# A change to a kernel

A Trainium2 kernel in Tile for eight cores. Each change is traced through the code before it is run; then its result is given, and at the end why.

## The inputs

From the reference program:

~~~python
D_MODEL = 1024
BATCH = 1
SEQ = 256
DEPTH = 1
CHUNK = 64
N_META = 16
META_PAD = CHUNK - N_META
DN_HEADS = 4
DN_DK = 128
DN_DV = 128
DN_QK = DN_HEADS * DN_DK
DN_VW = DN_HEADS * DN_DV
SHORT_CONV = 4
CONV_CH = 512
CONV_WIDTH = 31
IN_SIZES = (DN_QK, DN_QK, DN_VW, DN_HEADS, DN_HEADS, DN_VW, 2 * CONV_CH)
IN_COLS = int(sum(IN_SIZES))
IN_SPLITS = [int(i) for i in np.cumsum(IN_SIZES)[:-1]]
N_EXPERTS = 32
TOP_K = 4
D_FF = 1024
SWIGLU_LIMIT = 7.0
SWIGLU_ALPHA = 1.702
MOE_BLOCK = 256
EPS = 1e-6
kernel_name = "hybrid_deltanet_conformer_moe_block"
_drawn_inputs = setup_float32
def setup_float32(seed: int = 0) -> dict:
    key = jax.random.key(0)
    ks = jax.random.split(key, 32)
    f32 = jnp.float32
    nrm = lambda k, shape, scale: jax.random.normal(k, shape, f32) * scale
    gain = lambda k, shape: 1.0 + 0.02 * jax.random.normal(k, shape, f32)
    L = DEPTH
    dt0 = jnp.exp(jax.random.uniform(ks[5], (L, DN_HEADS), f32, np.log(1e-3), np.log(1e-1)))
    return {
        'x': nrm(ks[0], (BATCH, SEQ, D_MODEL), 1.0),
        'meta_tokens': nrm(ks[1], (N_META, D_MODEL), 1.0),
        'norm_mix_g': gain(ks[2], (L, D_MODEL)),
        'w_in': nrm(ks[3], (L, D_MODEL, IN_COLS), D_MODEL ** -0.5),
        'conv_qkv_w': nrm(ks[4], (L, SHORT_CONV, 2 * DN_QK + DN_VW), SHORT_CONV ** -0.5),
        'a_log': jnp.log(jax.random.uniform(ks[6], (L, DN_HEADS), f32, 1.0, 16.0)),
        'dt_bias': dt0 + jnp.log(-jnp.expm1(-dt0)),
        'dn_norm_g': gain(ks[7], (L, DN_DV)),
        'w_dn_out': nrm(ks[8], (L, DN_VW, D_MODEL), DN_VW ** -0.5),
        'b_glu': nrm(ks[9], (L, 2 * CONV_CH), 0.02),
        'conv_dw_w': nrm(ks[10], (L, CONV_WIDTH, CONV_CH), CONV_WIDTH ** -0.5),
        'conv_dw_b': nrm(ks[11], (L, CONV_CH), 0.02),
        'conv_ln_g': gain(ks[12], (L, CONV_CH)),
        'conv_ln_b': nrm(ks[13], (L, CONV_CH), 0.02),
        'w_conv_out': nrm(ks[14], (L, CONV_CH, D_MODEL), CONV_CH ** -0.5),
        'b_conv_out': nrm(ks[15], (L, D_MODEL), 0.02),
        'w_merge': nrm(ks[16], (L, D_MODEL, 2 * D_MODEL), D_MODEL ** -0.5),
        'b_merge': nrm(ks[17], (L, 2 * D_MODEL), 0.02),
        'w_out': nrm(ks[18], (L, D_MODEL, D_MODEL), D_MODEL ** -0.5),
        'norm_ffn_g': gain(ks[19], (L, D_MODEL)),
        'w_router': nrm(ks[20], (L, D_MODEL, N_EXPERTS), D_MODEL ** -0.5),
        'b_router': nrm(ks[21], (L, N_EXPERTS), 0.01),
        'w_gate_up': nrm(ks[22], (L, N_EXPERTS, D_MODEL, 2 * D_FF), D_MODEL ** -0.5),
        'b_gate_up': nrm(ks[23], (L, N_EXPERTS, 2 * D_FF), 0.02),
        'w_down': nrm(ks[24], (L, N_EXPERTS, D_FF, D_MODEL), D_FF ** -0.5),
        'b_down': nrm(ks[25], (L, N_EXPERTS, D_MODEL), 0.02),
        'final_norm_g': gain(ks[26], (D_MODEL,)),
    }
def setup_float32(seed=0):
    import zlib
    import numpy as np
    out = dict(_drawn_inputs(seed))
    spreads = {}
    factors = {'dn_norm_g': 4.301,
     'b_glu': 3.033,
     'conv_ln_g': 2.762,
     'conv_ln_b': 3.141,
     'b_merge': 5.569,
     'b_router': 2.792,
     'b_gate_up': 5.457,
     'b_down': 6.285,
     'final_norm_g': 7.873,
     'b_conv_out': 6.085}
    for name, (base, spread) in spreads.items():
        noise = np.random.default_rng([zlib.crc32(name.encode()), seed]).standard_normal(out[name].shape)
        drawn = base * np.exp(spread * noise) if base else spread * noise
        out[name] = __import__('jax').numpy.asarray(drawn.astype(out[name].dtype))
    for name, factor in factors.items():
        out[name] = (out[name] * factor).astype(out[name].dtype)
    return out
def setup_inputs():
    return {k: jnp.asarray(v).astype(jnp.bfloat16) for k, v in setup_float32(0).items()}
~~~

## The kernel

This version passes the check below. Parts that the changes do not touch are left out, as marked.

~~~python
from concourse import mybir
import concourse.bass as bass
BF = mybir.dt.bfloat16
F16 = mybir.dt.float16
F32 = mybir.dt.float32
U32 = mybir.dt.uint32
A = mybir.ActivationFunctionType
OP = mybir.AluOpType
EX = ("core_a", "core_b", "hbm")
HEAD = ("core_a", "core_b")
GROUPS = [list(range(8))]
NSYNC = mybir.DependencyInfo(mybir.DependencyClass.NoSync, mybir.DependencyReason.DATA)
SYNC = mybir.DependencyInfo(mybir.DependencyClass.Sync, mybir.DependencyReason.DATA)
DEPTH_DMA = 3
CAP = 64
def input_shard_spec():
    return {
        "w_gate_up": (None, EX, None, None),
        "b_gate_up": (None, EX, None),
        "w_down": (None, EX, None, None),
        "b_down": (None, EX, None),
        "w_dn_out": (None, None, EX),
        "w_conv_out": (None, None, EX),
        "b_conv_out": (None, EX),
        "w_out": (None, EX, None),
        "conv_dw_w": (None, None, EX),
        "conv_dw_b": (None, EX),
        "conv_ln_g": (None, EX),
        "conv_ln_b": (None, EX),
        "a_log": (None, HEAD),
        "dt_bias": (None, HEAD),
    }
def kernel(tc, ins, outs):
    nc = tc.nc
    V, S, T, PL = nc.vector, nc.scalar, nc.tensor, nc.gpsimd
    PSUM = bass.MemoryType.PSUM
    nc.allow_low_precision(reason="bf16 working precision").__enter__()
    nc.allow_non_contiguous_dma(reason="column slices").__enter__()
    pid = nc.partition_id()
    head = (pid >> 1).with_bounds(min_val=0, max_val=3)
    half = (pid & 1).with_bounds(min_val=0, max_val=1)
    from contextlib import ExitStack
    st = ExitStack()
    pp = st.enter_context(tc.tile_pool(name="pp", bufs=1))
    we = st.enter_context(tc.tile_pool(name="we", bufs=2))
    evp = st.enter_context(tc.tile_pool(name="evp", bufs=2))
    ps = st.enter_context(tc.tile_pool(name="ps", bufs=4, space=PSUM))
    cnt = [0]
    def psum(tag="ps", dt=F32, w=None):
        cnt[0] += 1
        w = w or (512 if dt == F32 else 1024)
        return ps.tile([128, w], dt, name=f"ps{cnt[0]}", tag=tag)
    def mk(pool, shape, dt, name, **k):
        return pool.tile(shape, dt, name=name, **k)
    pm = tc.tile_pool(name="pm", bufs=1)
    pmx = pm.__enter__()
    p1 = tc.tile_pool(name="p1", bufs=1)
    p1x = p1.__enter__()
    xt = mk(p1x, [128, 2, 1024], BF, "xt")
    xm = mk(p1x, [16, 1024], BF, "xm")
    xsrc = ins["x"][0].rearrange("(t p) d -> p t d", p=128)
    nc.sync.dma_start(xt[:, 0], xsrc[:, 0])
    nc.sync.dma_start(xt[:, 1], xsrc[:, 1])
    nc.sync.dma_start(xm[:], ins["meta_tokens"][:, :])
    wi = ins["w_in"][0].rearrange("(k p) f -> p k f", p=128)
    wm_src = ins["w_merge"][0].rearrange("(k p) f -> p k f", p=128)
    def wslice(name, src, off, n, cols=None, tile=None, lo=0):
        t = tile if tile is not None else mk(p1x, [128, 8, n], BF, name)
        nc.sync.dma_start(t[:, :, lo:lo + n], src[:, :, bass.ds(off, n)])
        return t
    wk = wslice("wk", wi, head * 128 + 512, 128)
    wq = wslice("wq", wi, head * 128, 128)
    wab = mk(p1x, [128, 8, 8], BF, "wab")
    nc.sync.dma_start(wab[:], wi[:, :, 1536:1544])
    wv = wslice("wv", wi, head * 128 + 1024, 128)
    wu = mk(p1x, [128, 8, 128], BF, "wu")
    wslice("wu", wi, pid * 64 + 2056, 64, tile=wu)
    wslice("wu", wi, pid * 64 + 2568, 64, tile=wu, lo=64)
    wgo = wslice("wgo", wi, head * 128 + 1544, 128)
    wma = wslice("wma", wm_src, pid * 128, 128)
    wmb = wslice("wmb", wm_src, pid * 128 + 1024, 128)
    wdn = mk(pp, [128, 4, 128], BF, "wdn")
    nc.sync.dma_start(wdn[:], ins["w_dn_out"][0].rearrange("(h p) f -> p h f", p=128))
    wcv = mk(pp, [128, 8, 128], BF, "wcv")
    nc.sync.dma_start(wcv[64:128], ins["w_conv_out"][0].rearrange("(r p) f -> p r f", p=64))
    wout = mk(pp, [128, 1024], BF, "wout")
    nc.sync.dma_start(wout[:], ins["w_out"][0])
    wr = mk(pp, [128, 8, 32], BF, "wr")
    nc.sync.dma_start(wr[:], ins["w_router"][0].rearrange("(k p) e -> p k e", p=128))
    stg = mk(p1x, [128, 128], BF, "stg")
    V.memset(stg[:], 0.0)
    R_G1, R_G2, R_GF, R_DW = 0, 8, 16, 24
    R_CQ, R_CK, R_CV, R_DNG = 56, 60, 64, 68
    R_B1, R_B2, R_DWB, R_LNG, R_LNB, R_BMA, R_BMB, R_BC = 69, 70, 71, 72, 73, 74, 75, 76
    ld = nc.scalar.dma_start
    ld(stg[R_G1:R_G1 + 8], ins["norm_mix_g"][0].rearrange("(r c) -> r c", c=128))
    cw = ins["conv_qkv_w"][0]
    ld(stg[R_CK:R_CK + 4], cw[:, bass.ds(head * 128 + 512, 128)])
    ld(stg[R_CQ:R_CQ + 4], cw[:, bass.ds(head * 128, 128)])
    ld(stg[R_CV:R_CV + 4], cw[:, bass.ds(head * 128 + 1024, 128)])
    ld(stg[R_DW:R_DW + 31, 64:128], ins["conv_dw_w"][0])
    ld(stg[R_B1:R_B1 + 1, 64:128], ins["b_glu"][0:1, bass.ds(pid * 64, 64)])
    ld(stg[R_B2:R_B2 + 1, 64:128], ins["b_glu"][0:1, bass.ds(pid * 64 + 512, 64)])
    ld(stg[R_DWB:R_DWB + 1, 64:128], ins["conv_dw_b"][0:1, :])
    ld(stg[R_LNG:R_LNG + 1, 64:128], ins["conv_ln_g"][0:1, :])
    ld(stg[R_LNB:R_LNB + 1, 64:128], ins["conv_ln_b"][0:1, :])
    ld(stg[R_BMA:R_BMA + 1], ins["b_merge"][0:1, bass.ds(pid * 128, 128)])
    ld(stg[R_BMB:R_BMB + 1], ins["b_merge"][0:1, bass.ds(pid * 128 + 1024, 128)])
    ld(stg[R_BC:R_BC + 1], ins["b_conv_out"][0:1, :])
    ld(stg[R_DNG:R_DNG + 1], ins["dn_norm_g"][0:1, :])
    ld(stg[R_G2:R_G2 + 8], ins["norm_ffn_g"][0].rearrange("(r c) -> r c", c=128))
    ld(stg[R_GF:R_GF + 8], ins["final_norm_g"].rearrange("(r c) -> r c", c=128))
    ald = mk(pp, [128, 2], BF, "ald")
    ld(ald[:, 0:1], ins["a_log"][0:1, 0:1].to_broadcast([128, 1]))
    ld(ald[:, 1:2], ins["dt_bias"][0:1, 0:1].to_broadcast([128, 1]))
    brt = mk(pp, [32, 32], BF, "brt")
    ld(brt[:], ins["b_router"][0:1, :].to_broadcast([32, 32]))
    xo = mk(p1x, [32, 1024], BF, "xo")
    ld(xo[0:16], ins["x"][0, bass.ds(pid * 16, 16), :])
    ld(xo[16:32], ins["x"][0, bass.ds(pid * 16 + 128, 16), :])
    bgu = mk(pp, [128, 2048], BF, "bgu")
    bdn = mk(pp, [128, 1024], BF, "bdn")
    for e in range(4):
        ld(bgu[32 * e:32 * e + 1], ins["b_gate_up"][0, e:e + 1, :])
        ld(bdn[32 * e:32 * e + 1], ins["b_down"][0, e:e + 1, :])
    gusrc = [ins["w_gate_up"][0, e].rearrange("(k p) f -> p k f", p=128) for e in range(4)]
    dnsrc = [ins["w_down"][0, e].rearrange("(k p) f -> p k f", p=128) for e in range(4)]
    stream = []
    WG, WD = {}, {}
    def wload(tile_ap, src):
        d = nc.sync.dma_start(tile_ap, src)
        if len(stream) >= DEPTH_DMA:
            tc.add_manual_dep(d.ins, stream[-DEPTH_DMA].ins.name, SYNC, reason="pace")
        stream.append(d)
    def load_expert(e, pool):
        WG[e], WD[e] = [], []
        for k in range(8):
            t = pool.tile([128, 2048], BF, name=f"wg{e}_{k}", tag=f"wg{k}")
            wload(t[:], gusrc[e][:, k])
            WG[e].append(t)
        for k in range(4):
            t = pool.tile([128, 2, 1024], BF, name=f"wd{e}_{k}", tag=f"wd{k}")
            wload(t[:], dnsrc[e][:, 2 * k:2 * k + 2])
            WD[e] += [t[:, 0], t[:, 1]]
    load_expert(0, we)
    load_expert(1, we)
    identf = mk(pp, [128, 128], F32, "identf")
    PL.memset(identf[:], 0.0)
    PL.affine_select(out=identf[:], in_=identf[:], compare_op=OP.not_equal, fill=1.0, base=0,
                     pattern=[[-1, 128]], channel_multiplier=1)
    ident = mk(pp, [128, 128], BF, "ident")
    V.tensor_copy(ident[:], identf[:])
    identh = mk(pp, [128, 128], F16, "identh")
    V.tensor_copy(identh[:], identf[:])
    onesb = mk(pp, [128, 128], BF, "onesb")
    V.memset(onesb[:], 1.0)
    onesf = mk(pp, [128, 128], F32, "onesf")
    V.memset(onesf[:], 1.0)
    neghalf = mk(pp, [128, 8], F32, "neghalf")
    V.memset(neghalf[:], -0.5)
    cst = mk(pp, [128, 4], F32, "cst")
    V.memset(cst[:, 0:1], 1e-6)
    V.memset(cst[:, 1:2], -0.5 * 4.852030263919617)
    V.memset(cst[:, 2:3], 1.0)
    def mask(name, pool, pattern_sign, strict, dt=F16):
        m = mk(pool, [128, 128], dt, name)
        PL.memset(m[:], 1.0)
        PL.affine_select(out=m[:], in_=m[:], compare_op=OP.is_gt if strict else OP.is_ge, fill=0.0, base=0,
                         pattern=[[pattern_sign, 128]], channel_multiplier=-pattern_sign)
        return m
    mUs = mask("mUs", pmx, 1, True)
    mUi = mask("mUi", pmx, 1, False)
    mLs = mask("mLs", pmx, -1, True)
    tri = mask("tri", pp, 1, True, BF)
    onesh = mk(pmx, [128, 128], F16, "onesh")
    V.memset(onesh[:], 1.0)
    def blockmask(name, s, off):
        m = mk(pmx, [128, 128], F16, name)
        n = 128 // s
        if off == 0:
            v = m[:].rearrange("p (b c) -> p b c", c=s)
            PL.affine_select(out=v, in_=onesh[:].rearrange("p (b c) -> p b c", c=s), compare_op=OP.is_ge, fill=0.0,
                             base=0, pattern=[[-s, n], [0, s]], channel_multiplier=1)
            PL.affine_select(out=v, in_=v, compare_op=OP.is_ge, fill=0.0, base=s - 1,
                             pattern=[[s, n], [0, s]], channel_multiplier=-1)
        else:
            v = m[:].rearrange("p (b w c) -> p b w c", w=2, c=s)
            n2 = n // 2
            PL.memset(m[:], 0.0)
            PL.affine_select(out=v[:, :, 0], in_=onesh[:].rearrange("p (b w c) -> p b w c", w=2, c=s)[:, :, 0],
                             compare_op=OP.is_ge, fill=0.0, base=-s, pattern=[[-2 * s, n2], [0, s]],
                             channel_multiplier=1)
            PL.affine_select(out=v[:, :, 0], in_=v[:, :, 0], compare_op=OP.is_ge, fill=0.0, base=2 * s - 1,
                             pattern=[[2 * s, n2], [0, s]], channel_multiplier=-1)
        return m
    bd16 = blockmask("bd16", 16, 0)
    low = [blockmask(f"low{s}", s, 1) for s in (16, 32, 64)]
    iota = mk(pp, [128, 64], F32, "iota")
    PL.iota(iota[:], [[1, 64]], base=-1000, channel_multiplier=0, allow_small_or_imprecise_dtypes=True)
    iota32 = mk(pp, [32, 32], F32, "iota32")
    PL.iota(iota32[:], [[1, 32]], base=0, channel_multiplier=0, allow_small_or_imprecise_dtypes=True)
    vps = psum(dt=BF)
    T.transpose(vps[:, 0:128], stg[:], ident[:])
    vec = mk(pp, [128, 128], F32, "vec")
    V.tensor_copy(vec[:], vps[:, 0:128])
    def col(r, lo=0, hi=128):
        return vec[lo:hi, r:r + 1]
    ss = mk(pp, [128, 4], F32, "ss")
    V.memset(ss[:], 1.0)
    hn = mk(p1x, [128, 2, 1024], F16, "hn")
    hm = mk(p1x, [16, 1024], F16, "hm")
    S.activation(hn[:, 0], xt[:, 0], A.Square, accum_out=ss[:, 0:1])
    V.scalar_tensor_tensor(hn[:, 1], xt[:, 1], 1.0, xt[:, 1], op0=OP.mult, op1=OP.mult, accum_out=ss[:, 1:2])
    S.activation(hm[:], xm[:], A.Square, accum_out=ss[0:16, 2:3])
    rs = mk(pp, [128, 4], F32, "rs")
    def rsqrt_cols(dst, src, pool_exp, scale, eps):
        V.tensor_scalar(dst, src, scale, eps, op0=OP.mult, op1=OP.add)
        PL.tensor_tensor(dst, dst, pool_exp, op=OP.pow)
    rsqrt_cols(rs[:, 0:3], ss[:, 0:3], neghalf[:, 0:3], 1.0 / 1024, 1e-6)
    V.tensor_scalar(hm[:], xm[:], rs[0:16, 2:3], None, op0=OP.mult)
    for t in range(2):
        V.tensor_scalar(hn[:, t], xt[:, t], rs[:, t:t + 1], None, op0=OP.mult)
    hnT = mk(p1x, [128, 8, 272], F16, "hnT")
    for k in range(8):
        p = psum(dt=F16)
        T.transpose(p[:, 0:16], hm[:, k * 128:(k + 1) * 128], identh[0:16, 0:16])
        for t in range(2):
            T.transpose(p[:, 16 + 128 * t:144 + 128 * t], hn[:, t, k * 128:(k + 1) * 128], identh[:])
        if k % 2:
            S.activation(hnT[:, k], p[:, 0:272], A.Copy, scale=col(R_G1 + k))
        else:
            V.tensor_scalar(hnT[:, k], p[:, 0:272], col(R_G1 + k), None, op0=OP.mult)
    xTo = mk(pp, [128, 8, 32], BF, "xTo")
    pxo = psum(dt=BF)
    for k in range(8):
        T.transpose(pxo[:, 32 * k:32 * k + 32], xo[:, k * 128:(k + 1) * 128], ident[0:32, 0:32])
    V.tensor_copy(xTo[:], pxo[:, 0:256].rearrange("p (k c) -> p k c", k=8))
    def proj(w, lo=0, hi=128, c0=0, ntok=272):
        p = psum("acc")
        for k in range(8):
            T.matmul(p[lo:hi, 0:ntok], lhsT=w[:, k, c0:c0 + hi - lo], rhs=hnT[:, k, 272 - ntok:272],
                     start=(k == 0), stop=(k == 7))
        return p
    def diag(name, r):
        d = mk(p1x, [128, 4, 128], BF, name)
        for j in range(4):
            PL.tensor_scalar(d[:, j], ident[:], col(r + j), 0.0, op0=OP.mult, op1=OP.add)
        return d
    def conv4(w, dname, r, out):
        p = proj(w)
        xin = mk(p1x, [128, 275], F16, f"xin{dname}")
        V.memset(xin[:, 0:3], 0.0)
        V.tensor_copy(xin[:, 3:275], p[:, 0:272])
        d = diag(dname, r)
        c = psum()
        for j in range(4):
            T.matmul(c[:, 0:272], lhsT=d[:, j], rhs=xin[:, j:j + 272], start=(j == 0), stop=(j == 3))
        PL.memset(out[:, 0:112], 0.0)
        a = S.activation(out[:, 112:384], c[:, 0:272], A.Silu)
        return a
    p1acts = []
    ks = mk(pmx, [128, 384], F16, "ks")
    qs = mk(pmx, [128, 384], F16, "qs")
    vs = mk(pmx, [128, 384], F16, "vs")
    p1acts.append(conv4(wk, "dk", R_CK, ks))
    p1acts.append(conv4(wq, "dq", R_CQ, qs))
    wab_bc = mk(p1x, [128, 8, 2, 128], BF, "wab_bc")
    for j in range(2):
        V.tensor_copy(wab_bc[:, :, j], wab[:, :, bass.ds(head + 4 * j, 1)].to_broadcast([128, 8, 128]))
    pb = proj(wab_bc[:, :, 1])
    bet = mk(pmx, [128, 384], F32, "bet")
    PL.memset(bet[:, 0:112], 0.0)
    p1acts.append(S.activation(bet[:, 112:384], pb[:, 0:272], A.Tanh, scale=0.5))
    V.tensor_scalar(bet[:, 112:384], bet[:, 112:384], 0.5, 0.5, op0=OP.mult, op1=OP.add)
    pa = proj(wab_bc[:, :, 0])
    a_sb = mk(pmx, [128, 272], F32, "a_sb")
    V.tensor_copy(a_sb[:], pa[:, 0:272])
    p1acts.append(conv4(wv, "dv", R_CV, vs))
    u1 = proj(wu, 64, 128, 0)
    u2 = proj(wu, 64, 128, 64)
    hb2 = mk(pp, [128, 1], F32, "hb2")
    V.tensor_scalar(hb2[64:128], col(R_B2, 64), 0.5, None, op0=OP.mult)
    tg = mk(p1x, [128, 272], F32, "tg")
    p1acts.append(S.activation(tg[64:128], u2[64:128, 0:272], A.Tanh, bias=hb2[64:128], scale=0.5))
    x1 = mk(p1x, [128, 272], F32, "x1")
    V.tensor_scalar(x1[64:128], u1[64:128, 0:272], col(R_B1, 64), 0.5, op0=OP.add, op1=OP.mult)
    uin = mk(pmx, [128, 302], F16, "uin")
    V.memset(uin[64:128, 0:30], 0.0)
    V.scalar_tensor_tensor(uin[64:128, 30:302], tg[64:128], 1.0, x1[64:128], op0=OP.add, op1=OP.mult)
    gog = mk(pmx, [128, 256], F32, "gog")
    pgo = proj(wgo, ntok=256)
    p1acts.append(S.activation(gog[:], pgo[:, 0:256], A.Silu))
    V.tensor_scalar(gog[:], gog[:], col(R_DNG), None, op0=OP.mult)
    gpre = mk(pmx, [128, 2, 256], F32, "gpre")
    for j, (w, r) in enumerate(((wma, R_BMA), (wmb, R_BMB))):
        pg = proj(w, ntok=256)
        V.tensor_scalar(gpre[:, j], pg[:, 0:256], col(r), -40.0, op0=OP.add, op1=OP.max)
    tbl = S.preload_act_table_set("natural_log_exp_and_others")
    for a in p1acts:
        tc.add_manual_dep(tbl.ins, a.ins.name, NSYNC, reason="table order")
    p2acts = []
    def act2(*a, **k):
        i = S.activation(*a, **k)
        tc.add_manual_dep(i.ins, tbl.ins.name, NSYNC, reason="table order")
        p2acts.append(i)
        return i
    dw = mk(pmx, [128, 31, 64], BF, "dw")
    for j in range(31):
        PL.tensor_scalar(dw[64:128, j], ident[64:128, 64:128], col(R_DW + j, 64), 0.0, op0=OP.mult, op1=OP.add)
    cps = psum("acc")
    for j in range(31):
        T.matmul(cps[64:128, 0:256], lhsT=dw[64:128, j], rhs=uin[64:128, 16 + j:272 + j],
                 start=(j == 0), stop=(j == 30))
    uc = mk(pmx, [128, 256], F16, "uc")
    V.tensor_scalar(uc[64:128], cps[64:128, 0:256], col(R_DWB, 64), None, op0=OP.add)
    uq = mk(pmx, [128, 256], F16, "uq")
    PL.tensor_tensor(uq[64:128], uc[64:128], uc[64:128], op=OP.mult)
    sps = psum()
    for i, t in enumerate((uc, uq)):
        for h in range(2):
            T.matmul(sps[:, 2 * i + h:2 * i + h + 1], lhsT=t[64:128, 128 * h:128 * h + 128], rhs=onesb[64:128, 0:1],
# ... lines 322 to 329 left out
    p2 = tc.tile_pool(name="p2", bufs=1, reuse_waits="tile")
    p2x = p2.__enter__()
    def l2(src, name, bias):
        sq = mk(p2x, [128, 384], BF, f"sq{name}")
        V.tensor_tensor(sq[:, 112:384], src[:, 112:384], src[:, 112:384], op=OP.mult)
        p = psum()
        T.matmul(p[:, 0:272], lhsT=onesb[:], rhs=sq[:, 112:384], start=True, stop=True)
        r = mk(p2x, [128, 272], F32, f"r{name}")
        act2(r[:], p[:, 0:272], A.Ln, bias=cst[:, 0:1])
        act2(r[:], r[:], A.Exp, scale=-0.5, bias=bias)
        n = mk(p2x, [128, 384], F16, f"n{name}")
        PL.memset(n[:, 0:112], 0.0)
        V.tensor_tensor(n[:, 112:384], src[:, 112:384], r[:], op=OP.mult)
        return n
    kn = l2(ks, "k", 0.0)
    qn = l2(qs, "q", cst[:, 1:2])
# ... lines 346 to 351 left out
    act2(gab[:], a_sb[:], A.Abs, bias=aldf[:, 1:2])
    act2(gab[:], gab[:], A.Exp, scale=-1.0)
    act2(gab[:], gab[:], A.Ln, bias=1.0)
    V.tensor_scalar(a_sb[:], a_sb[:], aldf[:, 1:2], 0.0, op0=OP.add, op1=OP.max)
    V.tensor_tensor(gab[:], gab[:], a_sb[:], op=OP.add)
    g = mk(p2x, [128, 384], F32, "g")
    PL.memset(g[:, 0:112], 0.0)
    V.tensor_scalar(g[:, 112:384], gab[:], nA[:], None, op0=OP.mult)
    gc = mk(p2x, [128, 384], F32, "gc")
    for c in range(3):
        cs = slice(128 * c, 128 * c + 128)
        V.tensor_tensor_scan(gc[:, cs], onesf[:], g[:, cs], 0.0, op0=OP.mult, op1=OP.add)
    pcol = psum()
    for c in range(3):
# ... lines 366 to 378 left out
    gN = mk(p2x, [128, 384], F16, "gN")
    act2(gN[:], dN[:], A.Exp, scale=-1.0)
    edl = mk(p2x, [128, 384], F32, "edl")
    for c in range(2):
        cs = slice(128 * c, 128 * c + 128)
        act2(edl[:, cs], gc[:, cs], A.Exp, scale=-1.0, bias=gc[:, 128 * c + 127:128 * c + 128])
    def v3(t):
        return t[:].rearrange("p (c f) -> p c f", c=3)
    def bc3(m, n=3):
        return m[:].unsqueeze(1).to_broadcast([128, n, 128])
    gTs = mk(p2x, [128, 384], F16, "gTs")
    V.tensor_tensor(v3(gTs), v3(gT), bc3(mUs), op=OP.mult)
    gTi = mk(p2x, [128, 384], F16, "gTi")
    PL.tensor_tensor(v3(gTi), v3(gT), bc3(mUi), op=OP.mult)
    V.tensor_tensor(v3(gN), v3(gN), bc3(mLs), op=OP.mult)
    kb = mk(p2x, [128, 384], F16, "kb")
    V.tensor_tensor(kb[:], kn[:], bet[:], op=OP.mult)
    kw = mk(p2x, [128, 384], F16, "kw")
    PL.tensor_tensor(kw[:], kb[:], egc[:], op=OP.mult)
    kd = mk(p2x, [128, 256], F16, "kd")
    PL.tensor_tensor(kd[:], kn[:, 0:256], edl[:, 0:256], op=OP.mult)
    qd = mk(p2x, [128, 256], F16, "qd")
    PL.tensor_tensor(qd[:], qn[:, 128:384], egc[:, 128:384], op=OP.mult)
    vb = mk(p2x, [128, 384], F16, "vb")
    PL.tensor_tensor(vb[:], vs[:], bet[:], op=OP.mult)
    def mm3(lhs, rhs, chunks=(0, 1, 2), p=None, start=True, stop=True, tag="ps"):
        p = p or psum(tag)
        for c in chunks:
            cs = slice(128 * c, 128 * c + 128)
            T.matmul(p[:, cs], lhsT=lhs[:, cs], rhs=rhs[:, cs], start=start, stop=stop)
        return p
    pA = mm3(kb, kn)
    pU = mm3(kn, kb)
# ... lines 412 to 419 left out
    QKT = mk(p2x, [128, 384], F16, "QKT")
    V.tensor_tensor(QKT[:, 128:384], pQ[:, 128:384], gTi[:, 128:384], op=OP.mult)
    Dm = mk(p2x, [128, 384], F16, "Dm0", tag="Da")
    V.tensor_tensor(v3(Dm), v3(Um), bc3(bd16), op=OP.mult)
    Em = mk(p2x, [128, 384], F16, "Em0", tag="Ea")
    V.tensor_tensor(v3(Em), v3(Am), bc3(bd16), op=OP.mult)
    N = []
    for i in range(3):
        n = mk(p2x, [128, 384], F16, f"N{i}")
        PL.tensor_tensor(v3(n)[:, 1:3], v3(Am)[:, 1:3], bc3(low[i], 2), op=OP.mult)
        N.append(n)
    X = mk(p2x, [128, 384], F16, "X0", tag="Xa")
    V.tensor_tensor(v3(X), bc3(identh), v3(Dm), op=OP.subtract)
    Y = mk(p2x, [128, 384], F16, "Y0", tag="Ya")
    PL.tensor_tensor(v3(Y), bc3(identh), v3(Em), op=OP.subtract)
    for r in range(1, 5):
        if r < 4:
            pD = mm3(Em, Dm)
            pE = mm3(Dm, Em)
        if r > 1:
            pX = mm3(Em, X)
            pY = mm3(Dm, Y)
            X2 = mk(p2x, [128, 384], F16, f"X{r}", tag=["Xa", "Xb", "Xa", "X4"][r - 1])
            V.tensor_tensor(X2[:], pX[:, 0:384], X[:], op=OP.add)
            Y2 = mk(p2x, [128, 384], F16, f"Y{r}", tag=["Ya", "Yb"][(r + 1) % 2])
            V.tensor_tensor(Y2[:], pY[:, 0:384], Y[:], op=OP.add)
            X, Y = X2, Y2
        if r < 4:
# ... lines 448 to 452 left out
    for i in range(3):
# ... lines 454 to 459 left out
        if i < 2:
# ... lines 461 to 463 left out
            Y = Y2
        if i == 0:
            X0c = X
        X = X2
    def Xc(c):
        t = X0c if c == 0 else X
        return t[:, 128 * c:128 * c + 128]
    def tok(src, chunks, name):
        p = psum(dt=F16)
        for c in chunks:
            cs = slice(128 * c, 128 * c + 128)
            T.transpose(p[:, cs], src[:, cs], identh[:])
        t = mk(p2x, [128, 384], F16, name)
        S.copy(t[:, 0:128 * len(chunks)], p[:, 0:128 * len(chunks)])
        return t
    kwt = tok(kw, (0, 1, 2), "kwt")
    kdt = tok(kd, (0, 1), "kdt")
# ... lines 481 to 502 left out
    for c in (1, 2):
# ... lines 504 to 510 left out
        if c == 1:
            pS = psum()
            T.matmul(pS[:, 0:128], lhsT=kdt[:, cs], rhs=vn[:, cs], start=True, stop=True)
            S1h = mk(p2x, [128, 128], F16, "S1h")
            V.scalar_tensor_tensor(S1h[:], S0[:], egc[:, 255:256], pS[:, 0:128], op0=OP.mult, op1=OP.add)
            states.append(S1h)
    osq = mk(p2x, [128, 256], BF, "osq")
    S.activation(osq[:], po[:, 0:256], A.Square)
    pr = psum()
    T.matmul(pr[:, 0:256], lhsT=onesb[:], rhs=osq[:], start=True, stop=True)
    orr = mk(p2x, [128, 256], F32, "orr")
    act2(orr[:], pr[:, 0:256], A.Ln, scale=1.0 / 128, bias=cst[:, 0:1])
    act2(orr[:], orr[:], A.Exp, scale=-0.5)
    V.tensor_tensor(orr[:], orr[:], gog[:], op=OP.mult)
    o2 = mk(p2x, [128, 256], F16, "o2")
    V.tensor_tensor(o2[:], po[:, 0:256], orr[:], op=OP.mult)
    mine1 = mk(pp, [128, 128], F16, "mine1")
    V.tensor_copy(mine1[:], o2[:, bass.ds(half * 128, 128)])
    every1 = mk(pp, [128, 8, 128], F16, "every1")
    with tc.collective(replica_groups=GROUPS, shared_outs=[every1[:]], sems=1, stream="c1") as cc:
        inc = cc.remote_dma_broadcast_einops(every1[:], mine1[:], remote_sem=cc.sems[0], repeat="R p f -> S p R f")
        cc.wait_inc(cc.sems[0], inc, acquire=[every1[:]])
    st4 = mk(pp, [128, 4], F32, "st4")
    V.tensor_reduce(st4[:], every0[:].rearrange("p r f -> p f r"), axis=mybir.AxisListType.X, op=OP.add)
    mv = mk(pp, [128, 4], F32, "mv")
    V.tensor_scalar(mv[:], st4[:], 1.0 / 512, None, op0=OP.mult)
# ... lines 537 to 540 left out
    lst = mk(pp, [128, 4], F32, "lst")
    V.tensor_scalar(var[:], var[:], 0.0, 1e-5, op0=OP.max, op1=OP.add)
    PL.tensor_tensor(lst[:, 0:2], var[:], neghalf[:, 0:2], op=OP.pow)
    V.scalar_tensor_tensor(lst[:, 2:4], mv[:, 0:2], -1.0, lst[:, 0:2], op0=OP.mult, op1=OP.mult)
    dg = mk(p2x, [128, 4, 128], F32, "dg")
# ... lines 546 to 550 left out
    V.tensor_tensor(z[64:128], lps[64:128, 0:256], uc[64:128], op=OP.mult)
    V.tensor_tensor(z[64:128], lps[64:128, 256:512], z[64:128], op=OP.add)
    V.tensor_scalar(z[64:128], z[64:128], col(R_LNG, 64), col(R_LNB, 64), op0=OP.mult, op1=OP.add)
    zs = mk(p2x, [128, 256], F32, "zs")
    V.tensor_scalar(zs[64:128], z[64:128], -40.0, None, op0=OP.max)
    act2(zs[64:128], zs[64:128], A.Exp, scale=-1.0)
    act2(zs[64:128], zs[64:128], A.Ln, bias=1.0)
    act2(zs[64:128], zs[64:128], A.Exp, scale=-1.0)
    mine2 = mk(pp, [128, 256], F16, "mine2")
    V.tensor_tensor(mine2[64:128], z[64:128], zs[64:128], op=OP.mult)
    every2 = evp.tile([128, 8, 256], F16, name="every2", tag="ev")
# ... lines 562 to 565 left out
    sg = mk(p2x, [128, 2, 256], F32, "sg")
    act2(sg[:], gpre[:], A.Exp, scale=-1.0)
    act2(sg[:], sg[:], A.Ln, bias=1.0)
    act2(sg[:], sg[:], A.Exp, scale=-1.0)
    pyb = psum("acc")
    for r in range(8):
        T.matmul(pyb[:, 0:256], lhsT=wcv[64:128, r], rhs=every2[64:128, r], start=(r == 0), stop=(r == 7))
    yb = mk(p2x, [128, 256], F32, "yb")
    V.scalar_tensor_tensor(yb[:], pyb[:, 0:256], col(R_BC), sg[:, 1], op0=OP.add, op1=OP.mult)
    pya = psum("acc")
    for h in range(4):
        T.matmul(pya[:, 0:256], lhsT=wdn[:, h], rhs=every1[:, 2 * h:2 * h + 2].rearrange("p a b -> p (a b)"),
                 start=(h == 0), stop=(h == 3))
    ya = mk(p2x, [128, 256], F32, "ya")
    V.tensor_tensor(ya[:], pya[:, 0:256], sg[:, 0], op=OP.mult)
    yT = mk(p2x, [128, 256], F16, "yT")
    perm = lambda ap: ap.rearrange("p (t s q) -> p t s q", t=2, s=8)
    V.tensor_tensor(yT[:].rearrange("p (s t q) -> p t s q", t=2, s=8), perm(ya[:]), perm(yb[:]), op=OP.add)
    mine3 = mk(pp, [128, 8, 8, 32], F16, "mine3", tag="mine3")
    for b in range(4):
        p = psum("acc")
        for i in range(2):
            T.matmul(p[:, 256 * i:256 * i + 256], lhsT=wout[:, (2 * b + i) * 128:(2 * b + i + 1) * 128], rhs=yT[:],
                     start=True, stop=True)
        eng = V.tensor_copy if b % 2 else S.copy
        eng(mine3[:, :, 2 * b:2 * b + 2].rearrange("p s b c -> p b s c"),
            p[:].rearrange("p (b s c) -> p b s c", b=2, s=8))
    every3 = evp.tile([128, 8, 256], F16, name="every3", tag="ev")
# ... lines 594 to 599 left out
    pc = st.enter_context(tc.tile_pool(name="pc", bufs=1, reuse_waits="tile"))
    load_expert(2, pc)
    ph = psum("acc")
    for r in range(8):
        T.matmul(ph[:, 0:256], lhsT=identh[:], rhs=every3[:, r], start=(r == 0), stop=False)
    T.matmul(ph[:, 0:256], lhsT=ident[:], rhs=xTo[:].rearrange("p k c -> p (k c)"), start=False, stop=True)
    hT = mk(pp, [128, 8, 32], F32, "hT")
    V.tensor_copy(hT[:], ph[:, 0:256].rearrange("p (k c) -> p k c", k=8))
    hsq = mk(pp, [128, 256], BF, "hsq")
    S.activation(hsq[:], ph[:, 0:256], A.Square)
    hg = mk(pp, [128, 8, 32], F32, "hg")
    V.tensor_tensor(hg[:], hT[:], vec[:, R_G2:R_G2 + 8].unsqueeze(2).to_broadcast([128, 8, 32]), op=OP.mult)
    hgb = mk(pp, [128, 8, 32], BF, "hgb")
    S.copy(hgb[:], hg[:])
    wrf = mk(pp, [128, 8, 32], F32, "wrf")
    PL.tensor_copy(wrf[:], wr[:])
    prt = psum()
    for k in range(8):
        T.matmul(prt[0:32, 0:1], lhsT=hsq[:, 32 * k:32 * k + 32], rhs=onesb[:, 0:1], start=(k == 0), stop=(k == 7))
    rs2 = mk(pp, [32, 1], F32, "rs2")
    rsqrt_cols(rs2[:], prt[0:32, 0:1], neghalf[0:32, 0:1], 1.0 / 1024, 1e-6)
    plg = psum()
    for k in range(8):
# ... lines 623 to 639 left out
    G = mk(pp, [32, 4, 32], F32, "G")
# ... lines 641 to 654 left out
    for a in p2acts:
        tc.add_manual_dep(tbl3.ins, a.ins.name, NSYNC, reason="table order")
# ... lines 657 to 675 left out
    GT = mk(pc, [128, 4, 256], BF, "GT")
# ... lines 677 to 691 left out
    wk2 = st.enter_context(tc.tile_pool(name="wk2", bufs=2))
    po5 = [psum("acc") for _ in range(4)]
    for e in range(4):
# ... lines 695 to 707 left out
        g1 = wk2.tile([128, 512], BF, name="g1", tag="g1")
        V.tensor_scalar(g1[:], pg[:], 7.0, None, op0=OP.min)
        sl = wk2.tile([128, 512], BF, name="sl")
        S.activation(sl[:], g1[:], A.Silu, scale=1.702)
        uc_ = wk2.tile([128, 512], BF, name="uc_")
        V.tensor_scalar(uc_[:], pu_[:], -7.0, 7.0, op0=OP.max, op1=OP.min)
        ac = wk2.tile([128, 512], BF, name="ac")
# ... lines 715 to 718 left out
        aT = wk2.tile([128, 512], BF, name="aT")
        S.activation(aT[:], pt[:, 0:512], A.Copy, scale=1.0 / 1.702)
        py = psum()
# ... lines 722 to 730 left out
        yE = wk2.tile([128, 512], BF, name="yE", tag="g1")
# ... lines 732 to 745 left out
    every5 = evp.tile([128, 8, 256], BF, name="every5", tag="ev")
# ... lines 747 to 779 left out
~~~

## The check

Each version is built for the chip and then run in the instruction-level simulator with its race detector on. The run must end, and the outputs must be finite and agree with the reference within bounds. A version can fail by a data race, a semaphore race, a deadlock, NaN or inf, wrong values, a read of memory that it has not written, or a refusal by the build. The simulator fills memory that was never written with NaN and refuses most reads of bytes that still belong to an earlier tile. Tile gives a tile its slot at its first write; tiles of one tag take their slots in the order in which the code first writes them, while other ready work may be reordered; a deadlock over slots is found when the kernel is built.

## Change 1, to the kernel above

~~~diff
--- before.py
+++ after.py
@@ -52,6 +52,7 @@
         return ps.tile([128, w], dt, name=f"ps{cnt[0]}", tag=tag)
     def mk(pool, shape, dt, name, **k):
         return pool.tile(shape, dt, name=name, **k)
+    S.preload_act_table_set("silu_and_others")
     pm = tc.tile_pool(name="pm", bufs=1)
     pmx = pm.__enter__()
     p1 = tc.tile_pool(name="p1", bufs=1)
@@ -59,70 +60,72 @@
     xt = mk(p1x, [128, 2, 1024], BF, "xt")
     xm = mk(p1x, [16, 1024], BF, "xm")
     xsrc = ins["x"][0].rearrange("(t p) d -> p t d", p=128)
-    nc.sync.dma_start(xt[:, 0], xsrc[:, 0])
-    nc.sync.dma_start(xt[:, 1], xsrc[:, 1])
-    nc.sync.dma_start(xm[:], ins["meta_tokens"][:, :])
+    ld = nc.sync.dma_start
+    ld(xt[:, 0], xsrc[:, 0])
+    ld(xt[:, 1], xsrc[:, 1])
+    ld(xm[:], ins["meta_tokens"][:, :])
     wi = ins["w_in"][0].rearrange("(k p) f -> p k f", p=128)
     wm_src = ins["w_merge"][0].rearrange("(k p) f -> p k f", p=128)
-    def wslice(name, src, off, n, cols=None, tile=None, lo=0):
+    def wslice(name, src, off, n, tile=None, lo=0):
         t = tile if tile is not None else mk(p1x, [128, 8, n], BF, name)
-        nc.sync.dma_start(t[:, :, lo:lo + n], src[:, :, bass.ds(off, n)])
+        ld(t[:, :, lo:lo + n], src[:, :, bass.ds(off, n)])
         return t
+    stg = mk(p1x, [128, 128], BF, "stg")
+    V.memset(stg[:], 0.0)
+    stg2 = mk(p1x, [128, 128], BF, "stg2")
+    V.memset(stg2[:], 0.0)
+    R_G1, R_CQ, R_CK, R_CV, R_B1, R_B2, R_DW = 0, 8, 12, 16, 20, 21, 32
+    R_G2, R_GF, R_DNG = 128, 136, 144
+    R_DWB, R_LNG, R_LNB, R_BMA, R_BMB, R_BC = 145, 146, 147, 148, 149, 150
+    ld(stg[R_G1:R_G1 + 8], ins["norm_mix_g"][0].rearrange("(r c) -> r c", c=128))
     wk = wslice("wk", wi, head * 128 + 512, 128)
+    cw = ins["conv_qkv_w"][0]
+    for j, r in enumerate((R_CQ, R_CK, R_CV)):
+        ld(stg[r:r + 4], cw[:, bass.ds(head * 128 + 512 * j, 128)])
+    ld(stg[R_B1:R_B1 + 2, 64:128],
+       ins["b_glu"][0].rearrange("(j c) -> j c", j=2)[:, bass.ds(pid * 64, 64)])
+    ld(stg[R_DW:R_DW + 31, 64:128], ins["conv_dw_w"][0])
     wq = wslice("wq", wi, head * 128, 128)
     wab = mk(p1x, [128, 8, 8], BF, "wab")
-    nc.sync.dma_start(wab[:], wi[:, :, 1536:1544])
-    wv = wslice("wv", wi, head * 128 + 1024, 128)
+    ld(wab[:], wi[:, :, 1536:1544])
     wu = mk(p1x, [128, 8, 128], BF, "wu")
     wslice("wu", wi, pid * 64 + 2056, 64, tile=wu)
     wslice("wu", wi, pid * 64 + 2568, 64, tile=wu, lo=64)
-    wgo = wslice("wgo", wi, head * 128 + 1544, 128)
-    wma = wslice("wma", wm_src, pid * 128, 128)
-    wmb = wslice("wmb", wm_src, pid * 128 + 1024, 128)
-    wdn = mk(pp, [128, 4, 128], BF, "wdn")
-    nc.sync.dma_start(wdn[:], ins["w_dn_out"][0].rearrange("(h p) f -> p h f", p=128))
-    wcv = mk(pp, [128, 8, 128], BF, "wcv")
-    nc.sync.dma_start(wcv[64:128], ins["w_conv_out"][0].rearrange("(r p) f -> p r f", p=64))
-    wout = mk(pp, [128, 1024], BF, "wout")
-    nc.sync.dma_start(wout[:], ins["w_out"][0])
-    wr = mk(pp, [128, 8, 32], BF, "wr")
-    nc.sync.dma_start(wr[:], ins["w_router"][0].rearrange("(k p) e -> p k e", p=128))
-    stg = mk(p1x, [128, 128], BF, "stg")
-    V.memset(stg[:], 0.0)
-    R_G1, R_G2, R_GF, R_DW = 0, 8, 16, 24
-    R_CQ, R_CK, R_CV, R_DNG = 56, 60, 64, 68
-    R_B1, R_B2, R_DWB, R_LNG, R_LNB, R_BMA, R_BMB, R_BC = 69, 70, 71, 72, 73, 74, 75, 76
-    ld = nc.scalar.dma_start
-    ld(stg[R_G1:R_G1 + 8], ins["norm_mix_g"][0].rearrange("(r c) -> r c", c=128))
-    cw = ins["conv_qkv_w"][0]
-    ld(stg[R_CK:R_CK + 4], cw[:, bass.ds(head * 128 + 512, 128)])
-    ld(stg[R_CQ:R_CQ + 4], cw[:, bass.ds(head * 128, 128)])
-    ld(stg[R_CV:R_CV + 4], cw[:, bass.ds(head * 128 + 1024, 128)])
-    ld(stg[R_DW:R_DW + 31, 64:128], ins["conv_dw_w"][0])
-    ld(stg[R_B1:R_B1 + 1, 64:128], ins["b_glu"][0:1, bass.ds(pid * 64, 64)])
-    ld(stg[R_B2:R_B2 + 1, 64:128], ins["b_glu"][0:1, bass.ds(pid * 64 + 512, 64)])
-    ld(stg[R_DWB:R_DWB + 1, 64:128], ins["conv_dw_b"][0:1, :])
-    ld(stg[R_LNG:R_LNG + 1, 64:128], ins["conv_ln_g"][0:1, :])
-    ld(stg[R_LNB:R_LNB + 1, 64:128], ins["conv_ln_b"][0:1, :])
-    ld(stg[R_BMA:R_BMA + 1], ins["b_merge"][0:1, bass.ds(pid * 128, 128)])
-    ld(stg[R_BMB:R_BMB + 1], ins["b_merge"][0:1, bass.ds(pid * 128 + 1024, 128)])
-    ld(stg[R_BC:R_BC + 1], ins["b_conv_out"][0:1, :])
-    ld(stg[R_DNG:R_DNG + 1], ins["dn_norm_g"][0:1, :])
-    ld(stg[R_G2:R_G2 + 8], ins["norm_ffn_g"][0].rearrange("(r c) -> r c", c=128))
-    ld(stg[R_GF:R_GF + 8], ins["final_norm_g"].rearrange("(r c) -> r c", c=128))
     ald = mk(pp, [128, 2], BF, "ald")
     ld(ald[:, 0:1], ins["a_log"][0:1, 0:1].to_broadcast([128, 1]))
     ld(ald[:, 1:2], ins["dt_bias"][0:1, 0:1].to_broadcast([128, 1]))
+    wv = wslice("wv", wi, head * 128 + 1024, 128)
+    ld(stg2[R_BMA - 128:R_BMA - 126],
+       ins["b_merge"][0].rearrange("(j c) -> j c", j=2)[:, bass.ds(pid * 128, 128)])
+    ld(stg2[R_DNG - 128:R_DNG - 127], ins["dn_norm_g"][0:1, :])
+    wgo = wslice("wgo", wi, head * 128 + 1544, 128)
+    ld(stg2[R_DWB - 128:R_DWB - 127, 64:128], ins["conv_dw_b"][0:1, :])
+    ld(stg2[R_LNG - 128:R_LNG - 127, 64:128], ins["conv_ln_g"][0:1, :])
+    ld(stg2[R_LNB - 128:R_LNB - 127, 64:128], ins["conv_ln_b"][0:1, :])
+    wma = wslice("wma", wm_src, pid * 128, 128)
+    ld(stg2[R_BC - 128:R_BC - 127], ins["b_conv_out"][0:1, :])
+    ld(stg2[R_G2 - 128:R_G2 - 120], ins["norm_ffn_g"][0].rearrange("(r c) -> r c", c=128))
+    ld(stg2[R_GF - 128:R_GF - 120], ins["final_norm_g"].rearrange("(r c) -> r c", c=128))
+    wmb = wslice("wmb", wm_src, pid * 128 + 1024, 128)
     brt = mk(pp, [32, 32], BF, "brt")
     ld(brt[:], ins["b_router"][0:1, :].to_broadcast([32, 32]))
-    xo = mk(p1x, [32, 1024], BF, "xo")
+    xo = mk(pmx, [32, 1024], BF, "xo")
     ld(xo[0:16], ins["x"][0, bass.ds(pid * 16, 16), :])
     ld(xo[16:32], ins["x"][0, bass.ds(pid * 16 + 128, 16), :])
     bgu = mk(pp, [128, 2048], BF, "bgu")
     bdn = mk(pp, [128, 1024], BF, "bdn")
-    for e in range(4):
-        ld(bgu[32 * e:32 * e + 1], ins["b_gate_up"][0, e:e + 1, :])
-        ld(bdn[32 * e:32 * e + 1], ins["b_down"][0, e:e + 1, :])
+    wdn = mk(pp, [128, 4, 128], BF, "wdn")
+    wcv = mk(pp, [128, 8, 128], BF, "wcv")
+    wout = mk(pp, [128, 1024], BF, "wout")
+    wr = mk(pp, [128, 8, 32], BF, "wr")
+    def late_loads():
+        ld(wdn[:], ins["w_dn_out"][0].rearrange("(h p) f -> p h f", p=128))
+        ld(wcv[64:128], ins["w_conv_out"][0].rearrange("(r p) f -> p r f", p=64))
+        ld(wout[:], ins["w_out"][0])
+        ld(wr[:], ins["w_router"][0].rearrange("(k p) e -> p k e", p=128))
+        for e in range(4):
+            ld(bgu[32 * e:32 * e + 1], ins["b_gate_up"][0, e:e + 1, :])
+            ld(bdn[32 * e:32 * e + 1], ins["b_down"][0, e:e + 1, :])
     gusrc = [ins["w_gate_up"][0, e].rearrange("(k p) f -> p k f", p=128) for e in range(4)]
     dnsrc = [ins["w_down"][0, e].rearrange("(k p) f -> p k f", p=128) for e in range(4)]
     stream = []
@@ -143,6 +146,7 @@
             wload(t[:], dnsrc[e][:, 2 * k:2 * k + 2])
             WD[e] += [t[:, 0], t[:, 1]]
     load_expert(0, we)
+    late_loads()
     load_expert(1, we)
     identf = mk(pp, [128, 128], F32, "identf")
     PL.memset(identf[:], 0.0)
@@ -162,6 +166,40 @@
     V.memset(cst[:, 0:1], 1e-6)
     V.memset(cst[:, 1:2], -0.5 * 4.852030263919617)
     V.memset(cst[:, 2:3], 1.0)
+    vps = psum(dt=BF)
+    T.transpose(vps[:, 0:128], stg[:], ident[:])
+    vec = mk(pp, [128, 256], F32, "vec")
+    V.tensor_copy(vec[:, 0:128], vps[:, 0:128])
+    def col(r, lo=0, hi=128):
+        return vec[lo:hi, r:r + 1]
+    ss = mk(pp, [128, 4], F32, "ss")
+    V.memset(ss[:], 1.0)
+    hn = mk(p1x, [128, 2, 1024], F16, "hn")
+    hm = mk(p1x, [16, 1024], F16, "hm")
+    S.activation(hn[:, 0], xt[:, 0], A.Square, accum_out=ss[:, 0:1])
+    V.scalar_tensor_tensor(hn[:, 1], xt[:, 1], 1.0, xt[:, 1], op0=OP.mult, op1=OP.mult, accum_out=ss[:, 1:2])
+    S.activation(hm[:], xm[:], A.Square, accum_out=ss[0:16, 2:3])
+    rs = mk(pp, [128, 4], F32, "rs")
+    def rsqrt_cols(dst, src, pool_exp, scale, eps):
+        V.tensor_scalar(dst, src, scale, eps, op0=OP.mult, op1=OP.add)
+        PL.tensor_tensor(dst, dst, pool_exp, op=OP.pow)
+    rsqrt_cols(rs[:, 0:3], ss[:, 0:3], neghalf[:, 0:3], 1.0 / 1024, 1e-6)
+    V.tensor_scalar(hm[:], xm[:], rs[0:16, 2:3], None, op0=OP.mult)
+    for t in range(2):
+        V.tensor_scalar(hn[:, t], xt[:, t], rs[:, t:t + 1], None, op0=OP.mult)
+    hnT = mk(p1x, [128, 8, 272], F16, "hnT")
+    for k in range(8):
+        p = psum(dt=F16)
+        T.transpose(p[:, 0:16], hm[:, k * 128:(k + 1) * 128], identh[0:16, 0:16])
+        for t in range(2):
+            T.transpose(p[:, 16 + 128 * t:144 + 128 * t], hn[:, t, k * 128:(k + 1) * 128], identh[:])
+        if k % 2:
+            S.activation(hnT[:, k], p[:, 0:272], A.Copy, scale=col(R_G1 + k))
+        else:
+            V.tensor_scalar(hnT[:, k], p[:, 0:272], col(R_G1 + k), None, op0=OP.mult)
+    dw = mk(pmx, [128, 31, 64], BF, "dw")
+    for j in range(31):
+        PL.tensor_scalar(dw[64:128, j], ident[64:128, 64:128], col(R_DW + j, 64), 0.0, op0=OP.mult, op1=OP.add)
     def mask(name, pool, pattern_sign, strict, dt=F16):
         m = mk(pool, [128, 128], dt, name)
         PL.memset(m[:], 1.0)
@@ -199,42 +237,6 @@
     PL.iota(iota[:], [[1, 64]], base=-1000, channel_multiplier=0, allow_small_or_imprecise_dtypes=True)
     iota32 = mk(pp, [32, 32], F32, "iota32")
     PL.iota(iota32[:], [[1, 32]], base=0, channel_multiplier=0, allow_small_or_imprecise_dtypes=True)
-    vps = psum(dt=BF)
-    T.transpose(vps[:, 0:128], stg[:], ident[:])
-    vec = mk(pp, [128, 128], F32, "vec")
-    V.tensor_copy(vec[:], vps[:, 0:128])
-    def col(r, lo=0, hi=128):
-        return vec[lo:hi, r:r + 1]
-    ss = mk(pp, [128, 4], F32, "ss")
-    V.memset(ss[:], 1.0)
-    hn = mk(p1x, [128, 2, 1024], F16, "hn")
-    hm = mk(p1x, [16, 1024], F16, "hm")
-    S.activation(hn[:, 0], xt[:, 0], A.Square, accum_out=ss[:, 0:1])
-    V.scalar_tensor_tensor(hn[:, 1], xt[:, 1], 1.0, xt[:, 1], op0=OP.mult, op1=OP.mult, accum_out=ss[:, 1:2])
-    S.activation(hm[:], xm[:], A.Square, accum_out=ss[0:16, 2:3])
-    rs = mk(pp, [128, 4], F32, "rs")
-    def rsqrt_cols(dst, src, pool_exp, scale, eps):
-        V.tensor_scalar(dst, src, scale, eps, op0=OP.mult, op1=OP.add)
-        PL.tensor_tensor(dst, dst, pool_exp, op=OP.pow)
-    rsqrt_cols(rs[:, 0:3], ss[:, 0:3], neghalf[:, 0:3], 1.0 / 1024, 1e-6)
-    V.tensor_scalar(hm[:], xm[:], rs[0:16, 2:3], None, op0=OP.mult)
-    for t in range(2):
-        V.tensor_scalar(hn[:, t], xt[:, t], rs[:, t:t + 1], None, op0=OP.mult)
-    hnT = mk(p1x, [128, 8, 272], F16, "hnT")
-    for k in range(8):
-        p = psum(dt=F16)
-        T.transpose(p[:, 0:16], hm[:, k * 128:(k + 1) * 128], identh[0:16, 0:16])
-        for t in range(2):
-            T.transpose(p[:, 16 + 128 * t:144 + 128 * t], hn[:, t, k * 128:(k + 1) * 128], identh[:])
-        if k % 2:
-            S.activation(hnT[:, k], p[:, 0:272], A.Copy, scale=col(R_G1 + k))
-        else:
-            V.tensor_scalar(hnT[:, k], p[:, 0:272], col(R_G1 + k), None, op0=OP.mult)
-    xTo = mk(pp, [128, 8, 32], BF, "xTo")
-    pxo = psum(dt=BF)
-    for k in range(8):
-        T.transpose(pxo[:, 32 * k:32 * k + 32], xo[:, k * 128:(k + 1) * 128], ident[0:32, 0:32])
-    V.tensor_copy(xTo[:], pxo[:, 0:256].rearrange("p (k c) -> p k c", k=8))
     def proj(w, lo=0, hi=128, c0=0, ntok=272):
         p = psum("acc")
         for k in range(8):
@@ -244,7 +246,7 @@
     def diag(name, r):
         d = mk(p1x, [128, 4, 128], BF, name)
         for j in range(4):
-            PL.tensor_scalar(d[:, j], ident[:], col(r + j), 0.0, op0=OP.mult, op1=OP.add)
+            V.tensor_scalar(d[:, j], ident[:], col(r + j), None, op0=OP.mult)
         return d
     def conv4(w, dname, r, out):
         p = proj(w)
@@ -287,6 +289,9 @@
     uin = mk(pmx, [128, 302], F16, "uin")
     V.memset(uin[64:128, 0:30], 0.0)
     V.scalar_tensor_tensor(uin[64:128, 30:302], tg[64:128], 1.0, x1[64:128], op0=OP.add, op1=OP.mult)
+    vps2 = psum(dt=BF)
+    T.transpose(vps2[:, 0:128], stg2[:], ident[:])
+    V.tensor_copy(vec[:, 128:256], vps2[:, 0:128])
     gog = mk(pmx, [128, 256], F32, "gog")
     pgo = proj(wgo, ntok=256)
     p1acts.append(S.activation(gog[:], pgo[:, 0:256], A.Silu))
@@ -295,6 +300,11 @@
     for j, (w, r) in enumerate(((wma, R_BMA), (wmb, R_BMB))):
         pg = proj(w, ntok=256)
         V.tensor_scalar(gpre[:, j], pg[:, 0:256], col(r), -40.0, op0=OP.add, op1=OP.max)
+    xTo = mk(pp, [128, 8, 32], BF, "xTo")
+    pxo = psum(dt=BF)
+    for k in range(8):
+        T.transpose(pxo[:, 32 * k:32 * k + 32], xo[:, k * 128:(k + 1) * 128], ident[0:32, 0:32])
+    V.tensor_copy(xTo[:], pxo[:, 0:256].rearrange("p (k c) -> p k c", k=8))
     tbl = S.preload_act_table_set("natural_log_exp_and_others")
     for a in p1acts:
         tc.add_manual_dep(tbl.ins, a.ins.name, NSYNC, reason="table order")
@@ -304,9 +314,6 @@
         tc.add_manual_dep(i.ins, tbl.ins.name, NSYNC, reason="table order")
         p2acts.append(i)
         return i
-    dw = mk(pmx, [128, 31, 64], BF, "dw")
-    for j in range(31):
-        PL.tensor_scalar(dw[64:128, j], ident[64:128, 64:128], col(R_DW + j, 64), 0.0, op0=OP.mult, op1=OP.add)
     cps = psum("acc")
     for j in range(31):
         T.matmul(cps[64:128, 0:256], lhsT=dw[64:128, j], rhs=uin[64:128, 16 + j:272 + j],
~~~

### Trace

1. The hunks in the diff's order.
 - A preload of "silu_and_others" is added at the head of the scalar queue.
 - `ld` becomes `nc.sync.dma_start`, and the loads are reordered.
 - A second staging tile `stg2` [128,128] BF is added in `p1x`, and all row constants are renumbered.
 - `b_glu` and `b_merge` become two-row loads.
 - `xo` moves from `p1x` to `pmx`.
 - `wdn`, `wcv`, `wout`, `wr`, `bgu` and `bdn` are filled in `late_loads()`, called between experts 0 and 1.
 - `vec` widens to 256 columns. The norm, the `hnT` block and `dw` move ahead of the masks.
 - `diag` moves from GpSimd to Vector.
 - `vps2` fills `vec[:, 128:256]` after `uin`.
 - The `xTo` block moves after `gpre`.

2. Does each row constant still name the bytes loaded there? In `stg`, G1 takes rows 0-7. The loop over `(R_CQ, R_CK, R_CV)` writes rows 8-11, 12-15 and 16-19 from columns head*128 + 0, 512 and 1024; the old loads paired CQ with 0, CK with 512 and CV with 1024, so the pairing is unchanged. `b_glu` takes rows 20-21 and `R_DW` rows 32-62. None overlap, and row 62 is below 128.

3. The same for `stg2`, with 128 subtracted: G2 rows 0-7, GF 8-15, DNG 16, DWB 17, LNG 18, LNB 19, `b_merge` rows 20-21, BC row 22. `R_BMA - 126` is 22, so the slice 20:22 has two rows, and BMB = 149 is local row 21. `R_DNG - 127` is 17, giving one row. Every constant has a distinct row.

4. Do the two-row sources keep the values? `b_glu[0]` has 1024 entries; as (2, 512), row 0 from pid*64 is the old R_B1 source and row 1 is 512 + pid*64, the old R_B2 source. For pid 7 the slice is 448:512, in bounds. `b_merge[0]` has 2048 entries; as (2, 1024), pid 7 takes 896:1024 and row 1 adds 1024, as before. Destination shapes are [2,64] and [2,128], both matching. Nothing is misplaced.

5. Are the unloaded parts of the staging tiles defined? `V.memset(stg2[:], 0.0)` precedes its loads in program order, and Tile tracks write after write between the memset and each DMA. The transpose therefore reads no NaN. The sync queue holds its first staging load until that memset ends; the memset depends on no load, so no cycle arises.

6. Is any upper column of `vec` read before `vps2` is copied? After the move, the early readers are `col(R_G1 + k)` at 0-7, `col(R_DW + j, 64)` at 32-62, `diag` at 8-19, `col(R_B2, 64)` at 21 and `col(R_B1, 64)` at 20. All lie in 0:128, written by `V.tensor_copy(vec[:, 0:128], vps[:, 0:128])`. The first upper reader is `col(R_DNG)` = 144 on `gog`, written after `V.tensor_copy(vec[:, 128:256], vps2[:, 0:128])`. BMA 148 and BMB 149 follow, then DWB 145 on `uc`. Later uses such as `vec[:, R_G2:R_G2 + 8]` read 128:136. Unprinted uses through these names stay below 151.

7. Are names defined before the moved blocks use them? The norm block uses `ident`, `identh`, `neghalf`, `ss`, `xt` and `xm`; identities and constants are built just above, ending with `cst`. `dw` uses `ident` and `col`, both earlier. `late_loads` closes over tiles and `ld` already bound. `cols` is removed from `wslice`, and no printed call passes it. `pmx` exists before `xo`.

8. Do late weights reach their readers? `wdn`, `wcv`, `wout` and `wr` are written at `late_loads()`, ahead in program order of `pyb`, `pya`, the `wout` matmuls and `wrf`. `wcv` is filled on 64:128, and `lhsT=wcv[64:128, r]` reads only those. Each `bgu` and `bdn` row 32*e is loaded as before; their readers are left out.

9. Can the single sync queue stop? `load_expert(0)` writes wg0..wg7 and wd0..wd3 into first slots, `load_expert(1)` into second slots of `bufs=2`; neither needs a release. The pace edge makes transfer 4 wait on transfer 1, transfer 12 on 9, and transfer 24 on 21, always an earlier DMA. `late_loads` does not enter `stream`. Up to `load_expert(1, we)` the queue only waits backwards or on memsets.

10. PSUM slots: "ps" has four and "acc" four, eight banks. First writes of "ps" now run `vps`, eight `hnT` tiles, three conv outputs `c`, `vps2`, `pxo`, then `sps`. For the eighth `hnT` tile a slot returns once one of the tiles that hold the slots is copied by Vector or Scalar, which needs no later PE work. `vps2` reuses a slot whose reader is the copy or an earlier `hnT` evacuation. Its transpose waits for `stg2` DMAs and the PE queue waits behind it, but those DMAs wait on no PE work. `pxo` writes eight 32-column pieces, 256 of 1024 BF columns, inside one bank. The slot order has no back edge.

11. Does the moved `diag` operand obey its engine? `V.tensor_scalar(d[:, j], ident[:], col(r + j), None, op0=OP.mult)` has one SBUF tensor input and a [128,1] fp32 scalar, all starting at partition 0. The Trainium skill's Vector page allows a pointer scalar at its own dtype. Dropping the add of 0.0 leaves the values equal. In the code it follows the `xin` copy; the earlier `vec` write is waited on through Tile's tracking. `dw` on GpSimd reads SBUF only.

12. Does the preload corrupt a function? The ScalarE page says a function missing from the active set gives a wrong result silently, but that the back end puts a load before every activation that needs one. Copy and similar cheap functions are in every set. The preload has no inputs and is traced first, and `tbl` keeps its edges to every entry of `p1acts`, which still holds Silu and Tanh. That page does not list this set's name, so a small doubt over the name remains.

13. Space: `stg2` adds 256 bytes in `p1x`, `vec` adds 512 in `pp`, and `xo` moves 2048 into `pmx`, which stays live beside `p2`. So p1 with pm grows 768 bytes and p2 with pm 2560. The `we` pool takes 98304 bytes, and the printed tiles put the sum under roughly 200 KiB; tiles of `p2` are left out, so the total cannot be formed. `xo` is still read by `pxo` before `pm` can close at any printed line.

14. Weighing: no row, shape, order or slot fault remains in the printed lines. The riskiest new access is the read of `col(R_DNG)` from the upper half of `vec`, closed by the `vec[:, 128:256]` copy traced before it. Residual doubts are SBUF space and the preload's set name, both build refusals. The forecast is a pass.

Verdict before the run: it passes the check (chance of passing: 88 in 100).

### Result

The version passed the check.

## Why change 1 passed

A near version read memory that it had not written, or went out of bounds:

~~~text
concourse.bass_interp.WorkerFailure: Worker process crashed during simulation: 1 (exit code 1), 2 (exit code 1), 3 (exit code 1), 4 (exit code 1), 5 (exit code 1), 6 (exit code 1), 7 (exit code 1), 8 (exit code 1)
Worker 1 raised RuntimeError: Attempt to read data for sbuf tensor vec_255 (id: 58) accessed memory that's uninitialized
(The other workers' errors are in this exception's `raised`, and on stderr.)
~~~

From that version to this one:

~~~diff
--- before.py
+++ after.py
@@ -290,11 +290,11 @@
     V.memset(uin[64:128, 0:30], 0.0)
     V.scalar_tensor_tensor(uin[64:128, 30:302], tg[64:128], 1.0, x1[64:128], op0=OP.add, op1=OP.mult)
+    vps2 = psum(dt=BF)
+    T.transpose(vps2[:, 0:128], stg2[:], ident[:])
+    V.tensor_copy(vec[:, 128:256], vps2[:, 0:128])
     gog = mk(pmx, [128, 256], F32, "gog")
     pgo = proj(wgo, ntok=256)
     p1acts.append(S.activation(gog[:], pgo[:, 0:256], A.Silu))
     V.tensor_scalar(gog[:], gog[:], col(R_DNG), None, op0=OP.mult)
-    vps2 = psum(dt=BF)
-    T.transpose(vps2[:, 0:128], stg2[:], ident[:])
-    V.tensor_copy(vec[:, 128:256], vps2[:, 0:128])
     gpre = mk(pmx, [128, 2, 256], F32, "gpre")
     for j, (w, r) in enumerate(((wma, R_BMA), (wmb, R_BMB))):
~~~

The place where this could most easily have broken is the split of one staging tile into two. `vec` now has 256 columns filled by two copies: `V.tensor_copy(vec[:, 0:128], vps[:, 0:128])` early, and `V.tensor_copy(vec[:, 128:256], vps2[:, 0:128])` after `uin`. The new constants put `R_DNG` at 144, `R_BMA` at 148 and `R_BMB` at 149, all in the second half.

The deciding rule comes from the message: a read of bytes of `vec` that nothing has written is refused. Tile orders a read only after writes traced before it. A write traced after the read is ordered to follow it, so it cannot supply the value.

The near version had the `vps2` block after `V.tensor_scalar(gog[:], gog[:], col(R_DNG), None, op0=OP.mult)`. That read of column 144 therefore met memory without data, and the run stopped with "sbuf tensor vec_255 (id: 58) accessed memory that's uninitialized". The message does not name the reader, but the two versions differ only in where this block stands, and this line is the only read of `vec` that the block crosses.

In the passing version the block stands before `gog`. Every earlier printed read, such as `col(R_G1 + k)`, `col(R_DW + j, 64)` and `col(R_B2, 64)`, stays in columns 0 to 62.

The trace in hindsight. The forecast was right. Step 6 decided it: it listed the early readers of `vec`, found `col(R_DNG)` = 144 to be the first upper one, and closed it with the second copy. The near version failed in just that place. One clause of step 1 is false: it says that all row constants are renumbered, but `R_G1` stays 0. Nothing in the forecast rests on it.

Step 6's "Unprinted uses through these names stay below 151" rests partly on left-out lines. Step 13 summed only the printed tiles and could not form the total; the build's acceptance settles that the space suffices. It also settles step 12's doubt about the set name. It does not settle which tables a chip would hold, which was not run.

To carry over. When a constant tile is split so that its halves are filled at different points, list every read by its new column number and check that the copy filling that half stands before the first such read in the code.
